# A change to a kernel

A Trainium2 kernel in Tile. Each change is traced through the code before it is run; then its result is given, and at the end why.

## The inputs

From the reference program:

~~~python
D_MODEL = 2048
BATCH = 1
SEQ = 512
DEPTH = 1
DEC_BATCH = 8
DEC_SEQ = 16
PAST_LEN = 512
CHUNK = 64
QBLOCK = 128
HEAD_DIM = 128
SB_HEADS = 6
BAND_HEADS = 6
MEM_HEADS = 4
SB_WIDTH = SB_HEADS * HEAD_DIM
BAND_WIDTH = BAND_HEADS * HEAD_DIM
MEM_WIDTH = MEM_HEADS * HEAD_DIM
N_MEM = 256
BAND_LEFT_CHUNKS = 8
BAND_ROWS = BAND_LEFT_CHUNKS * CHUNK
MAX_REL = 256
IN_WIDTH = 4 * SB_WIDTH + 4 * BAND_WIDTH + 2 * MEM_WIDTH + 3 * D_MODEL
RMS_EPS = 1e-6
NEG_INF = -1e30
kernel_name = "sandwich_gated_stickbreak_chunkband_stream_step"
_drawn_inputs = setup_inputs
def setup_inputs(seed: int = 0) -> dict:
    key = jax.random.key(seed)
    ks = jax.random.split(key, 24)
    nrm = lambda k, shape, scale: jax.random.normal(k, shape, jnp.float32) * scale
    band_rows = min(BAND_ROWS, PAST_LEN)
    return {
        'x_prompt': nrm(ks[0], (BATCH, SEQ, D_MODEL), 1.0),
        'x_sample': nrm(ks[1], (DEC_BATCH, DEC_SEQ, D_MODEL), 1.0),
        'cache_sb_k': nrm(ks[2], (DEPTH, DEC_BATCH, PAST_LEN, SB_HEADS, HEAD_DIM), 1.0),
        'cache_sb_v': nrm(ks[3], (DEPTH, DEC_BATCH, PAST_LEN, SB_HEADS, HEAD_DIM), 1.0),
        'cache_band_k': nrm(ks[4], (DEPTH, DEC_BATCH, band_rows, BAND_HEADS, HEAD_DIM), 1.0),
        'cache_band_v': nrm(ks[5], (DEPTH, DEC_BATCH, band_rows, BAND_HEADS, HEAD_DIM), 1.0),
        'cache_mem_k': nrm(ks[6], (DEPTH, DEC_BATCH, N_MEM, MEM_HEADS, HEAD_DIM), 1.0),
        'cache_mem_v': nrm(ks[7], (DEPTH, DEC_BATCH, N_MEM, MEM_HEADS, HEAD_DIM), 1.0),
        'mem_prompt': nrm(ks[8], (BATCH, N_MEM, D_MODEL), 1.0),
        'g_pre': 1.0 + nrm(ks[9], (DEPTH, D_MODEL), 0.02),
        'w_in': nrm(ks[10], (DEPTH, D_MODEL, IN_WIDTH), D_MODEL ** -0.5),
        'rel_bias': nrm(ks[11], (DEPTH, BAND_HEADS, 2 * MAX_REL + 1), 0.1),
        'g_mem': 1.0 + nrm(ks[12], (DEPTH, D_MODEL), 0.02),
        'w_mem_kv': nrm(ks[13], (DEPTH, D_MODEL, 2 * MEM_WIDTH), D_MODEL ** -0.5),
        'w_up_sb': nrm(ks[14], (DEPTH, SB_WIDTH, D_MODEL), SB_WIDTH ** -0.5),
        'w_up_band': nrm(ks[15], (DEPTH, BAND_WIDTH, D_MODEL), BAND_WIDTH ** -0.5),
        'w_up_mem': nrm(ks[16], (DEPTH, MEM_WIDTH, D_MODEL), MEM_WIDTH ** -0.5),
        'w_out': nrm(ks[17], (DEPTH, D_MODEL, D_MODEL), D_MODEL ** -0.5),
        'g_post': 1.0 + nrm(ks[18], (DEPTH, D_MODEL), 0.02),
    }
def setup_inputs(seed=0):
    import zlib
    import numpy as np
    out = dict(_drawn_inputs(seed))
    spreads = {}
    factors = {'rel_bias': 4.855, 'g_mem': 2.902, 'g_post': 4.021}
    for name, (base, spread) in spreads.items():
        noise = np.random.default_rng([zlib.crc32(name.encode()), seed]).standard_normal(out[name].shape)
        drawn = base * np.exp(spread * noise) if base else spread * noise
        out[name] = __import__('jax').numpy.asarray(drawn.astype(out[name].dtype))
    for name, factor in factors.items():
        out[name] = (out[name] * factor).astype(out[name].dtype)
    return out
~~~

## The kernel

This version passes the check below. Parts that the changes do not touch are left out, as marked.

~~~python
from contextlib import ExitStack
import concourse.bass as bass
import concourse.tile as tile
from concourse import mybir
from concourse.masks import make_identity
from concourse._compat import with_exitstack
F32 = mybir.dt.float32
F32R = mybir.dt.float32r
AF = mybir.ActivationFunctionType
ALU = mybir.AluOpType
AX = mybir.AxisListType
PSUM = bass.MemoryType.PSUM
DRAM = bass.MemoryType.DRAM
P = 128
D = 2048
KB = D // P
KH = KB // 2
TP = 512
NB = 8
TS = 16
NT = TP + NB * TS
HF = NT // 2
PAST = 512
NMEM = 256
REL = 256
EXT = 656
# ... lines 27 to 35 stand in the diff
    ctx: ExitStack,
    tc: tile.TileContext,
    x_prompt, x_sample, cache_sb_k, cache_sb_v, cache_band_k, cache_band_v,
    cache_mem_k, cache_mem_v, mem_prompt, g_pre, w_in, rel_bias, g_mem, w_mem_kv,
    w_up_sb, w_up_band, w_up_mem, w_out, g_post,
    y_p, y_s, sbk_p, sbv_p, bdk_p, bdv_p, mk_p, mv_p, sbk_s, sbv_s, bdk_s, bdv_s,
# ... lines 42 to 48 stand in the diff
    pw = ctx.enter_context(tc.tile_pool(name="pw", bufs=2))
    const = ctx.enter_context(tc.tile_pool(name="const", bufs=1))
    xs = ExitStack()
    xpool = xs.enter_context(tc.tile_pool(name="xpool", bufs=1, side="right"))
    dpool = ctx.enter_context(tc.tile_pool(name="dpool", bufs=1, space=DRAM))
    ident = const.tile([P, P], F32, name="ident")
    make_identity(nc, ident)
    msb = const.tile([P, P], F32, name="msb")
    nsb = const.tile([P, P], F32, name="nsb")
    xq = [[tuple(xpool.tile([P, KH, HF], F32R, name=f"x{n}{i}{j}") for n in "hl") for j in range(2)] for i in range(2)]
# ... lines 59 to 64 stand in the diff
            return [(t_, prompt[t * P:(t + 1) * P])]
        rows = [32 * (b % 4) + TS * (b // 4) for b in range(NB)]
        return [(t_[r:r + TS], sample[b * TS:(b + 1) * TS]) for b, r in enumerate(rows)]
    def stream_order(ap):
        return ap.rearrange("p (j a i) -> p a j i", a=2, i=TS)
    def split(hi, lo, src):
        ACT.copy(hi, src)
        DVE.tensor_tensor(lo, src, hi.bitcast(F32), op=ALU.subtract)
    class Slab:
        def __init__(self, tiles, step):
            self.tiles, self.step = tiles, step
        def __getitem__(self, at):
            return self.tiles[at[1] // self.step][:, at[1] % self.step]
    def parts_of(srcs, pool=None, bufs=None):
        hs, ls = [], []
        for src in srcs:
            shape = list(src.shape)
            wh = (pool or pw).tile(shape, F32R, tag="wh", name="wh", bufs=bufs or B["wh"])
            wl = (pool or pw).tile(shape, F32R, tag="wl", name="wl", bufs=bufs or B["wl"])
            split(wh, wl, src)
            hs.append(wh)
            ls.append(wl)
        step = srcs[0].shape[1]
        return Slab(hs, step), Slab(ls, step)
    def load_w(src, shape, pool=None, bufs=None):
        raw = pw.tile(shape, F32, tag="wr", name="wr", bufs=B["wr"])
        SP.dma_start(raw, src)
        step = 512 // shape[2]
        return parts_of([raw[:, k:min(k + step, shape[1])] for k in range(0, shape[1], step)], pool, bufs)
# ... lines 94 to 99 left out
        DVE.tensor_tensor(q, r, r, op=ALU.mult)
        DVE.tensor_tensor(q, q, v, op=ALU.mult)
        DVE.tensor_scalar(q, q, -0.5, 1.5, op0=ALU.mult, op1=ALU.add)
        DVE.tensor_tensor(r, r, q, op=ALU.mult)
        return r
    psx = ExitStack()
    ps_acc = psx.enter_context(tc.tile_pool(name="ps_acc", bufs=2, space=PSUM))
    ps_a = psx.enter_context(tc.tile_pool(name="ps_a", bufs=4, space=PSUM))
    def bank(name):
        return ps_a.tile([P, 512], F32, tag="pa", name=name)
    def mm3(out, ah, al, bh, bl, start, stop):
        PE.matmul(out, ah, bh, start=start, stop=False)
        PE.matmul(out, ah, bl, start=False, stop=False)
        PE.matmul(out, al, bh, start=False, stop=stop)
    def proj(w, col, kn, src, acc, half=8):
        for k0 in range(0, kn, half):
            n = min(half, kn - k0)
            wh, wl = load_w(w[k0 * P:(k0 + n) * P, col:col + P].rearrange("(k p) c -> p k c", p=P), [P, n, P])
            for k in range(n):
                bh, bl = src(k0 + k)
                first, last = k0 + k == 0, k0 + k == kn - 1
                for a, b, f, l in ((wh, bh, True, False), (wh, bl, False, False), (wl, bh, False, True)):
                    for s in range(2):
                        PE.matmul(acc[:, s, :HF], a[:, k], b[s],
                                  start=first and f, stop=last and l)
    def x_src(k):
        h, l = ([xq[k // KH][j][n][:, k % KH] for j in range(2)] for n in range(2))
        return h, l
    def new_acc():
        return ps_acc.tile([P, 2, 512], F32, tag="acc", name="acc")
    def halves(t):
        return t.rearrange("p (s n) -> p s n", s=2)
    with ExitStack() as m0:
        pm = m0.enter_context(tc.tile_pool(name="pm", bufs=1))
# ... lines 134 to 148 left out
        tp = bank("tp")
# ... lines 150 to 154 left out
        for k0 in range(0, KB, 2):
            tp = bank("tp").rearrange("p (k n) -> p k n", k=2)
# ... lines 157 to 166 left out
        POOL.affine_select(mtmp, mtmp, pattern=[[-TS, NB], [-1, TS]], compare_op=ALU.is_gt,
                           fill=0.0, base=0, channel_multiplier=1)
        POOL.affine_select(mtmp, mtmp, pattern=[[TS, NB], [0, TS]], compare_op=ALU.is_ge,
                           fill=0.0, base=TS - 1, channel_multiplier=-1)
# ... lines 171 to 178 left out
        def norm_x(t):
# ... lines 180 to 185 left out
            for kg in range(4):
                tp = bank("tp")
# ... lines 188 to 205 left out
        for cb in range(2):
            acc = new_acc()
            for k0 in range(0, KB, 2):
                wh, wl = load_w(w_kv[k0 * P:(k0 + 2) * P, cb * 512:(cb + 1) * 512]
                                .rearrange("(k p) c -> p k c", p=P), [P, 2, 512])
                for kk in range(2):
                    k = k0 + kk
                    for t in range(2):
                        c = slice(t * P, (t + 1) * P)
                        mm3(acc[:, t], mh[:, k, c], ml[:, k, c], wh[:, kk], wl[:, kk], k == 0, k == KB - 1)
                for f in extra.get(cb * 8 + k0 // 2, ()):
                    f()
            kv = pm.tile([P, 2, 512], F32, tag="kv", name="kv")
            for t in range(2):
# ... lines 220 to 227 stand in the diff
        for t in (qm, wTm):
            POOL.memset(t, 0.0)
        return qm, wTm
    def masked(t, lead):
        ap = t[:, 0, 0, 0:TS] if lead else t[:, 0, 0:TS]
        part = list(ap.ap[0])
        n = (lead or 1) * 4
        return bass.AP(tensor=ap.tensor, offset=ap.offset, ap=[part, [64, n], [48, 2], [1, TS]])
    def ext_ap(h, off, dims):
        t = rext_d[h:h + 1, off:off + 1]
        return bass.AP(tensor=t.tensor, offset=t.offset, ap=dims)
    def interleave(*gens):
        gens = list(gens)
        while gens:
            for g in list(gens):
                try:
# ... lines 244 to 317 stand in the diff
                qb = 2 * pair + ql_
                nk = (qb + 1) * P
                n = max(256, nk)
# ... lines 321 to 329 stand in the diff
                        POOL.affine_select(t[:, nk - P:nk], t[:, nk - P:nk], pattern=[[-1, P]],
                                           compare_op=ALU.is_gt, fill=f, base=0, channel_multiplier=1)
                    stick(b, e, nk)
                else:
                    DVE.scalar_tensor_tensor(b[:, :nk], s[:, :nk], SCALE, strip[:, 0:nk][:, ::-1],
                                             op0=ALU.mult, op1=ALU.add)
                    softmax(b[:, :nk], b[:, :nk])
                yield
                tp = bank("tp")
                for kb in range(qb + 1):
                    PE.transpose(tp[:, kb * P:(kb + 1) * P], b[:, kb * P:(kb + 1) * P], ident)
                cc = slice(ql_ * P, (ql_ + 1) * P)
                split(wth[:, :qb + 1, cc], wtl[:, :qb + 1, cc], tp[:, :nk].rearrange("p (k n) -> p k n", n=P))
                yield
            o = bank("o")
            for kb in range(nkb):
                mm3(o[:, :256], vh[:, kb], vl[:, kb], wth[:, kb], wtl[:, kb], kb == 0, kb == nkb - 1)
            c = slice(pair * 256, pair * 256 + 256)
            DVE.tensor_tensor(sg[:, c], o[:, :256], sg[:, c], op=ALU.mult)
            yield
    def stick(b, e, n):
        DVE.tensor_tensor_scan(e[:, 0:n][:, ::-1], e[:, 0:n][:, ::-1], e[:, 0:n][:, ::-1], 1.0,
                               op0=ALU.mult, op1=ALU.bypass)
        DVE.tensor_tensor(b[:, 0:n - 1], b[:, 0:n - 1], e[:, 1:n], op=ALU.mult)
    def softmax(p, s, scale=1.0):
        t = pa.tile([P, 3], F32, tag="sm", name="sm", bufs=4)
        DVE.tensor_reduce(t[:, 0:1], s, op=ALU.max, axis=AX.X, negate=True)
        if scale != 1.0:
            DVE.tensor_scalar(t[:, 0:1], t[:, 0:1], scale, None, op0=ALU.mult)
        ACT.activation(p, s, AF.Exp, bias=t[:, 0:1], scale=scale, accum_out=t[:, 1:2])
        DVE.reciprocal(t[:, 2:3], t[:, 1:2])
# ... lines 361 to 367 stand in the diff
            mm3(s[:, :NMEM], qh[:, c], ql[:, c], kh, kl, True, True)
            b = pa.tile([P, NMEM], F32, tag="b", name="b", bufs=B["b"])
            softmax(b, s[:, :NMEM], SCALE)
            yield
            tp = bank("tp")
            for kb in range(2):
                PE.transpose(tp[:, kb * P:(kb + 1) * P], b[:, kb * P:(kb + 1) * P], ident)
            split(wth[:, :, c], wtl[:, :, c], tp[:, :NMEM].rearrange("p (k n) -> p k n", n=P))
            yield
        o = bank("o")
# ... lines 378 to 385 stand in the diff
        def load_v(b):
# ... lines 387 to 418 stand in the diff
            POOL.tensor_tensor(b[:, TP:], b[:, TP:], msb, op=ALU.mult)
            DVE.tensor_tensor(e[:, TP:], e[:, TP:], nsb, op=ALU.max)
            stick(b, e, NT)
        elif kind == "bd":
            for src, c, st in ((s, slice(0, TP), strips[0]), (s2[:, :P], slice(TP, NT), strips[1])):
                DVE.scalar_tensor_tensor(b[:, c], src, SCALE, st[:, ::-1], op0=ALU.mult, op1=ALU.add)
            softmax(b, b)
        else:
            softmax(b[:, :nc_], s[:, :nc_], SCALE)
# ... lines 428 to 440 stand in the diff
        yield
        steps = [(par, kb) for par in range(2) for kb in range(nkb)]
        if new:
            steps = ["new"] + steps
        for i, st in enumerate(steps):
            for j in range(4):
                if st == "new":
                    l, r = wn[:, 32 * j:32 * j + 32], vn
                else:
                    par, kb = st
                    l, r = wTm[:, kb, j, par * 32:par * 32 + 32], vcs[4 * par + j][:, kb]
                PE.matmul(o[32 * j:32 * j + 32, :P], l, r, start=i == 0, stop=i == len(steps) - 1,
                          tile_position=(0, 32 * j))
# ... lines 454 to 476 stand in the diff
            st3 = pa.tile([P, P], F32, tag="st3", name="st3")
            for bb in range(NB):
                SP.dma_start(st3[bb * TS:(bb + 1) * TS], ext_ap(h, 112, [[1, TS], [0, NB], [1, TS]]))
            for base, cm, step in ((TS - P, 1, TS), (P - 1, -1, -TS)):
# ... lines 481 to 625 stand in the diff
        r = po.tile([P, NT], F32, tag="or", name="or", bufs=2)
        SP.dma_start(r, osg_d[i])
        hh = po.tile([P, NT], F32R, tag="oh", name="oh")
        ll = po.tile([P, NT], F32R, tag="ol", name="ol")
        split(hh, ll, r)
        return hh, ll
    def o_src(k):
        return [[t[:, j * HF:(j + 1) * HF] for j in range(2)] for t in parts[k]]
    def up(i):
        w_up, nh, i0 = branches[i // KB]
# ... lines 636 to 639 left out
        sig = po.tile([P, NT], F32, tag="sig", name="sig")
        SP.dma_start(sig, sig_d[i])
        acc = new_acc()
        proj(w_up[0], j * P, nh, o_src, acc)
        if i < KB:
            DVE.tensor_tensor(halves(merged[:, j]), acc[:, :, :HF], halves(sig), op=ALU.mult)
        else:
            DVE.tensor_tensor(halves(sig), acc[:, :, :HF], halves(sig), op=ALU.mult)
# ... lines 648 to 658 stand in the diff
    SP.dma_start(gpb, g_post[0:1, :].to_broadcast([P, D]))
    yt = [py.tile([P, D], F32, name=f"yt{t}") for t in range(5)]
    ssq = py.tile([P, 5, 4], F32, name="ssq")
    for cb in range(4):
        cs = slice(cb * 512, (cb + 1) * 512)
        accs = [ps_y.tile([P, 512], F32, tag="ya", name="ya") for _ in range(5)]
        def w_slab(k0, *where):
            return load_w(w_o[k0 * P:(k0 + 2) * P, cs].rearrange("(k p) c -> p k c", p=P), [P, 2, 512], *where)
        def mm(t, k0, wh, wl):
# ... lines 668 to 677 left out
        for k0 in range(0, KB - 2 * late, 2):
            wh, wl = w_slab(k0)
# ... lines 680 to 715 left out
def kernel(**inputs):
# ... lines 717 to 721 left out
    for name in _INS:
        a = np.ascontiguousarray(inputs[name])
        arrays[f"in_{name}_dram"] = a
        args.append(nc.dram_tensor(f"in_{name}_dram", a.shape, mybir.dt.from_np(a.dtype), kind="ExternalInput").ap())
    for i, shape in enumerate(_OUTS):
        args.append(nc.dram_tensor(f"out_{i}_dram", shape, F32, kind="ExternalOutput").ap())
# ... lines 728 to 731 left out
~~~

## The check

Each version is built for the chip and then run in the instruction-level simulator with its race detector on. The run must end, and the outputs must be finite and agree with the reference within bounds. A version can fail by a data race, a semaphore race, a deadlock, NaN or inf, wrong values, a read of memory that it has not written, or a refusal by the build. The simulator fills memory that was never written with NaN and refuses most reads of bytes that still belong to an earlier tile. Tile gives a tile its slot at its first write; tiles of one tag take their slots in the order in which the code first writes them, while other ready work may be reordered; a deadlock over slots is found when the kernel is built.

## Change 1, to the kernel above

~~~diff
--- before.py
+++ after.py
@@ -27,9 +27,10 @@
 EPS = 1e-6
 NEG = -1e30
 SCALE = 128.0 ** -0.5
-B = dict(wr=3, wh=4, wl=4, kc=2, kt=4, vc=8, sg=3, b=1, e=1, raw=1, q=1, k=1, v=1, wt=1)
+B = dict(wr=3, wh=4, wl=4, kc=3, kt=3, vc=6, sg=3, b=2, q=2, v=1, wt=1, nat=1)
 LATE = 4
 FIRST = 4
+LAST = 24
 C_SB, C_BD, C_MM, C_GATE = 0, 3072, 6144, 7168
 @with_exitstack
 def stream_step_kernel(
@@ -42,7 +43,6 @@
 ):
     nc = tc.nc
     PE, ACT, DVE, POOL, SP = nc.tensor, nc.scalar, nc.vector, nc.gpsimd, nc.sync
-    KQ = SP
     x_p = x_prompt[0]
     x_s = x_sample.rearrange("b t d -> (b t) d")
     w_in, w_kv, w_o = w_in[0], w_mem_kv[0], w_out[0]
@@ -59,6 +59,10 @@
     rext_d = dpool.tile([6, EXT], F32, name="rext_d")
     kv_d = dpool.tile([NMEM, 1024], F32, name="kv_d")
     osg_d = [dpool.tile([P, NT], F32, name=f"osg_d{i}") for i in range(16)]
+    b12_d = [dpool.tile([P, KH, HF], F32, name=f"b12_d{i}") for i in range(2)]
+    sg_d = [dpool.tile([P, NT], F32, name=f"sg_d{i}") for i in range(16)]
+    q_d, k_d, v_d = ([tuple(dpool.tile([P, TP], F32, name=f"{n}{c}_d{i}") for c in "hl")
+                      + (dpool.tile([P, P], F32, name=f"{n}s_d{i}"),) for i in range(m)] for n, m in (("q", 16), ("k", 12), ("v", 12)))
     sig_d = [dpool.tile([P, NT], F32, name=f"sig_d{i}") for i in range(3 * KB)]
     def blocks(t_, prompt, sample, t):
         if t < 4:
@@ -220,8 +224,221 @@
                 ACT.activation(kv[:, t], acc[:, t], AF.Copy, scale=mr[t])
             POOL.dma_start((mk_p, mv_p)[cb].rearrange("l b (t p) h e -> p (l b t) (h e)", p=P), kv)
             POOL.dma_start(kv_d[:, cb * 512:(cb + 1) * 512].rearrange("(t p) c -> p t c", p=P), kv)
-    br = ExitStack()
-    stg = br.enter_context(tc.tile_pool(name="stg", bufs=3))
+    def operand(n, pool):
+        return tuple(pool.tile([P, KH, HF], F32R, name=f"t{c}{n}") for c in "hl")
+    def put_sig(i, sig):
+        ACT.dma_start(sig_d[i], sig)
+    gs = ExitStack()
+    stg = xs.enter_context(tc.tile_pool(name="stg", bufs=4))
+    tpool = gs.enter_context(tc.tile_pool(name="tpool", bufs=1, reuse_waits="tile"))
+    b11, b12, b21, b22 = xq[0][0], xq[0][1], xq[1][0], xq[1][1]
+    def gate(i):
+        acc = new_acc()
+        proj(w_in, C_GATE + i * P, KB, x_src, acc)
+        sig = stg.tile([P, NT], F32, tag="o", name="sig")
+        ACT.activation(halves(sig), acc[:, :, :HF], AF.Sigmoid)
+        put_sig(i, sig)
+    for d, t in zip(b12_d, b12):
+        ACT.dma_start(d, t.bitcast(F32))
+    t1, t2, t4 = (operand(n, tpool) for n in (1, 2, 4))
+    t3 = b12
+    sw = gs.enter_context(tc.tile_pool(name="sw", bufs=1, reuse_waits="tile"))
+    def flat():
+        return sw.tile([P, TP], F32, tag="nat", name="nat", bufs=B["nat"])
+    def whole(q, k, t):
+        DVE.tensor_tensor(t, q[0][:, k].bitcast(F32), q[1][:, k].bitcast(F32), op=ALU.add)
+        return t
+    def minus(to, k, a, b):
+        DVE.tensor_tensor(b, a, b, op=ALU.subtract)
+        split(to[0][:, k], to[1][:, k], b)
+    def sums(k):
+        r = stg.tile([P, NT], F32, tag="o", name="r")
+        r0, r1 = r[:, :HF], r[:, HF:]
+        r2 = flat()[:, :HF]
+        whole(b11, k, r0), whole(b12, k, r1), whole(b22, k, r2)
+        minus(t1, k, r1, r0)
+        minus(t2, k, r2, r0)
+        minus(t4, k, whole(b21, k, r1), r0)
+    for i in range(FIRST):
+        gate(i)
+        for k in range(KH * i // FIRST, KH * (i + 1) // FIRST):
+            sums(k)
+    def sums3():
+        for k in range(KH):
+            r = stg.tile([P, NT], F32, tag="o", name="r")
+            minus(t3, k, whole(b22, k, r[:, :HF]), whole(b12, k, r[:, HF:]))
+    psx.close()
+    psb = ExitStack()
+    ps_q = psb.enter_context(tc.tile_pool(name="ps_q", bufs=8, space=PSUM, reuse_waits="tile"))
+    def qbank(name):
+        return ps_q.tile([P, 512], F32, tag="q", name=name)
+    def load_quads(col):
+        raws = []
+        for h in range(2):
+            for c in range(2):
+                pool, n = ((pw, "wr"), (sw, "wr2"))[c]
+                t = pool.tile([P, 4, 2 * P], F32, tag=n, name=n, bufs=B["wr"])
+                r = (h * KH + c * 4) * P
+                last = SP.dma_start(t, w_in[r:r + 4 * P, col:col + 2 * P].rearrange("(k p) c -> p k c", p=P))
+                raws.append(t)
+        with tc.issue_after(last.ins if hasattr(last, "ins") else last):
+            cut_keys(7)
+        return [[[raws[2 * h + c][:, :, b * P:(b + 1) * P] for c in range(2)] for h in range(2)] for b in range(2)]
+    def pieces(t):
+        return [t[:, 4 * c:4 * c + 4] for c in range(2)]
+    LO, HI = slice(0, HF), slice(HF, NT)
+    class Gate:
+        def __init__(self, i):
+            self.i = i
+        def part(self, o, c, src):
+            ACT.activation(o[:, c], src, AF.Sigmoid)
+        def whole(self, o):
+            ACT.activation(o, o, AF.Sigmoid)
+        def done(self, o, q):
+            put_sig(self.i, o)
+    class Silu:
+        def __init__(self, to):
+            self.to = to
+        def part(self, o, c, src):
+            t = sw.tile([P, HF], F32, tag="sm", name="sm")
+            ACT.activation(t, src, AF.Sigmoid)
+            DVE.tensor_tensor(o[:, c], src, t, op=ALU.mult)
+        def whole(self, o):
+            for c in (LO, HI):
+                self.part(o, c, o[:, c])
+        def done(self, o, q):
+            SP.dma_start(self.to, o)
+    def two_parts(o, to):
+        h = flat()
+        split(h.bitcast(F32R), o.bitcast(F32R), o)
+        ACT.dma_start(to[0], h)
+        SP.dma_start(to[1], o)
+    class Queries:
+        def __init__(self, to):
+            self.to = to
+        def part(self, o, c, src):
+            if src.tensor is not o.tensor:
+                ACT.copy(o[:, c], src)
+        def whole(self, o):
+            pass
+        def done(self, o, q):
+            q.dma_start(self.to[2], o[:, TP:])
+            two_parts(o[:, :TP], self.to)
+    def natural_new(o, outs):
+        ns = sw.tile([P, P], F32, tag="ns", name="ns")
+        POOL.tensor_copy(ns.rearrange("p (a j i) -> p a j i", a=2, i=TS), stream_order(o[:, TP:]))
+        t = qbank("tn")
+        PE.transpose(t[:, :P], ns, ident)
+        new = sw.tile([P, P], F32, tag="new", name="new")
+        ACT.copy(new, t[:, :P])
+        ACT.dma_start(outs, new)
+        return ns, new
+    class Keys(Queries):
+        def __init__(self, to, outp, outs):
+            self.to, self.outp, self.outs = to, outp, outs
+        def done(self, o, q):
+            nat = flat()
+            DVE.transpose(nat, o[:, :TP])
+            for a in range(4):
+                SP.dma_start(self.outp[:, 32 * a:32 * a + 32].rearrange("(c i) j -> i c j", i=32),
+                             nat[32 * a:32 * a + 32].rearrange("p (c j) -> p c j", j=32))
+            ns, _ = natural_new(o, self.outs)
+            ACT.dma_start(self.to[2], ns)
+            two_parts(o[:, :TP], self.to)
+    class Values(Keys):
+        def done(self, o, q):
+            t0 = qbank("t0")
+            for t in range(4):
+                PE.transpose(t0[:, t * P:(t + 1) * P], o[:, t * P:(t + 1) * P], ident)
+            nat = o[:, :TP]
+            ACT.copy(nat, t0)
+            ACT.dma_start(self.outp.rearrange("(t p) e -> p t e", p=P), nat.rearrange("p (t e) -> p t e", t=4))
+            _, new = natural_new(o, self.outs)
+            ACT.dma_start(self.to[2], new)
+            two_parts(nat, self.to)
+    def comb(eng, a, b, op):
+        t = sw.tile([P, KH, P], F32, tag="ws", name="ws", bufs=3)
+        for c, o in enumerate(pieces(t)):
+            eng.tensor_tensor(o, a[c], b[c], op=op)
+        return pieces(t)
+    def product(bank_, w, x, first):
+        wh, wl = parts_of(w)
+        for k in range(KH):
+            for n, (a, b) in enumerate(((wh, x[0]), (wh, x[1]), (wl, x[0]))):
+                PE.matmul(bank_, a[:, k], b[:, k], start=first and k == 0 and n == 0, stop=k == KH - 1 and n == 2,
+                          skip_group_check=not first)
+    def add(t, q):
+        DVE.tensor_tensor(t, t, q, op=ALU.add)
+    def block_pair(col, e0, e1, before_t3=lambda: None):
+        (a11, a12), (a21, a22) = load_quads(col)
+        o0, o1 = (stg.tile([P, NT], F32, tag="o", name="o") for _ in range(2))
+        s1 = comb(POOL, a21, a22, ALU.add)
+        s2 = comb(POOL, s1, a11, ALU.subtract)
+        s3 = comb(POOL, a11, a21, ALU.subtract)
+        qa, qb = qbank("qa")[:, :HF], qbank("qb")[:, :HF]
+        product(qa, a11, b11, True)
+        ACT.copy(o0[:, LO], qa)
+        product(qb, a12, b21, True)
+        add(o0[:, LO], qb)
+        product(qa, s2, t2, False)
+        ACT.copy(o0[:, HI], qa)
+        qc = qbank("qc")[:, :HF]
+        product(qc, s1, t1, True)
+        ACT.copy(o1[:, HI], qc)
+        s4 = s2
+        for a, b in zip(a12, s2):
+            POOL.tensor_tensor(b, a, b, op=ALU.subtract)
+        product(qc, s4, b22, False)
+        add(o0[:, HI], qc)
+        before_t3()
+        product(qa, s3, t3, False)
+        add(o1[:, HI], qa)
+        e0.whole(o0)
+        e0.done(o0, SP)
+        product(qa, a22, t4, False)
+        e1.part(o1, HI, o1[:, HI])
+        e1.part(o1, LO, qa)
+        e1.done(o1, ACT)
+    def tokens(t):
+        return t.rearrange("l b t h e -> (l b t) h e")
+    caches = [(cache_sb_k, h) for h in range(6)] + [(cache_band_k, h) for h in range(6)] \
+        + [(cache_mem_k, h) for h in range(4)]
+    kx_d, cuts = [], []
+    for i, (t, h) in enumerate(caches):
+        n = t.shape[2]
+        kx_d.append([dpool.tile([P, 2 * n], F32, name=f"kx{i}_{b}") for b in range(NB // 2)])
+        cuts += [(kx_d[i][b], t[0, 2 * b:2 * b + 2, :, h], a) for b in range(NB // 2) for a in range(4)]
+    cuts = cuts[-64:] + cuts[:-64]
+    def cut_keys(n):
+        for to, src, a in cuts[:n]:
+            SP.dma_start(to[32 * a:32 * a + 32].rearrange("p (c i) -> p c i", i=32),
+                         src[:, :, 32 * a:32 * a + 32].rearrange("b (c j) i -> j (b c) i", j=32))
+        del cuts[:n]
+    jobs = []
+    for h in range(0, 4, 2):
+        jobs.append((C_MM + 512 + h * P, *(Silu(sg_d[12 + g]) for g in (h, h + 1))))
+        jobs.append((C_MM + h * P, *(Queries(q_d[12 + g]) for g in (h, h + 1))))
+    for c0, i0, (kp, vp, ks, vs) in ((C_SB, 0, (sbk_p, sbv_p, sbk_s, sbv_s)), (C_BD, 6, (bdk_p, bdv_p, bdk_s, bdv_s))):
+        for h in range(0, 6, 2):
+            hs = (h, h + 1)
+            jobs.append((c0 + 2304 + h * P, *(Silu(sg_d[i0 + g]) for g in hs)))
+            jobs.append((c0 + 1536 + h * P, *(Values(v_d[i0 + g], tokens(vp)[:, g], tokens(vs)[:, g]) for g in hs)))
+            jobs.append((c0 + h * P, *(Queries(q_d[i0 + g]) for g in hs)))
+            jobs.append((c0 + 768 + h * P, *(Keys(k_d[i0 + g], tokens(kp)[:, g], tokens(ks)[:, g]) for g in hs)))
+    for i in range(FIRST, 3 * KB - LAST, 2):
+        jobs.append((C_GATE + i * P, Gate(i), Gate(i + 1)))
+    for n, job in enumerate(jobs):
+        block_pair(*job, *([sums3] if n == 0 else []))
+    gs.close()
+    psb.close()
+    for t, d in zip(b12, b12_d):
+        SP.dma_start(t.bitcast(F32), d)
+    psc = ExitStack()
+    ps_g = psc.enter_context(tc.tile_pool(name="ps_c", bufs=3, space=PSUM, reuse_waits="tile"))
+    ps_s = psc.enter_context(tc.tile_pool(name="ps_s", bufs=2, space=PSUM, reuse_waits="tile"))
+    ps_a = psc.enter_context(tc.tile_pool(name="ps_d", bufs=3, space=PSUM, reuse_waits="tile"))
+    def sbank(name):
+        return ps_s.tile([P, 512], F32, tag="ps", name=name)
     def zero_padded(nkb):
         qm = pa.tile([P, 4, 64], F32, name="qm")
         wTm = pa.tile([P, nkb, 4, 64], F32, name="wTm")
@@ -244,74 +461,29 @@
                     next(g)
                 except StopIteration:
                     gens.remove(g)
-    def head_q(w, col, need_new=True):
-        acc = new_acc()
-        proj(w_in, col, KB, x_src, acc)
-        qh = pa.tile([P, TP], F32R, tag="qh", name="qh", bufs=B["q"])
-        ql = pa.tile([P, TP], F32R, tag="ql", name="ql", bufs=B["q"])
-        for d, c in ((slice(0, HF), acc[:, 0, :HF]), (slice(HF, TP), acc[:, 1, :TP - HF])):
-            split(qh[:, d], ql[:, d], c)
-        qs = acc[:, 1, HF - P:HF]
-        qr = None
-        if need_new:
-            qr = pa.tile([P, P], F32, tag="qr", name="qr")
-            ACT.copy(qr, qs)
+    def head_split(src, name, shape, bufs):
+        h, l = (pa.tile(shape, F32R, tag=name + n, name=name + n, bufs=bufs) for n in "hl")
+        split(h, l, src)
+        return h, l
+    def query(qs):
         DVE.tensor_copy(masked(qm, 0), qs.rearrange("p (j a i) -> p j a i", j=4, a=2))
-        return qh, ql, qr
-    def natural_new(src, outs, name):
-        ns = pa.tile([P, P], F32, tag=name + "T", name=name + "T")
-        POOL.tensor_copy(ns.rearrange("p (a j i) -> p a j i", a=2, i=TS), stream_order(src[:, TP:]))
-        new = pa.tile([P, P], F32, tag=name, name=name)
-        t1 = bank("t1")
-        PE.transpose(t1[:, :P], ns, ident)
-        ACT.copy(new, t1[:, :P])
-        POOL.dma_start(outs, new)
-        return new, ns
-    def head_k(col, outp, outs):
-        acc = new_acc()
-        proj(w_in, col, KB, x_src, acc)
-        kr = pa.tile([P, NT], F32, tag="rawT", name="kr", bufs=B["raw"])
-        ACT.copy(halves(kr), acc[:, :, :HF])
-        kh = pa.tile([P, TP], F32R, tag="kh", name="kh", bufs=B["k"])
-        kl = pa.tile([P, TP], F32R, tag="kl", name="kl", bufs=B["k"])
-        split(kh, kl, kr[:, :TP])
-        nat = pa.tile([P, TP], F32, tag="nat", name="natk")
-        DVE.transpose(nat, kr[:, :TP])
-        for a in range(4):
-            KQ.dma_start(outp[:, 32 * a:32 * a + 32].rearrange("(c i) j -> i c j", i=32),
-                         nat[32 * a:32 * a + 32].rearrange("p (c j) -> p c j", j=32))
-        _, kn = natural_new(kr, outs, "kn")
-        return kn, kh, kl
-    def head_v(col, outp, outs):
-        acc = new_acc()
-        proj(w_in, col, KB, x_src, acc)
-        vt = pa.tile([P, NT], F32, tag="rawT", name="vt", bufs=B["raw"])
-        ACT.copy(halves(vt), acc[:, :, :HF])
-        nat = pa.tile([P, 4, P], F32, tag="nat", name="nat")
-        t0 = bank("t0")
-        for t in range(4):
-            PE.transpose(t0[:, t * P:(t + 1) * P], vt[:, t * P:(t + 1) * P], ident)
-        DVE.tensor_copy(nat, t0.rearrange("p (t n) -> p t n", t=4))
-        POOL.dma_start(outp.rearrange("(t p) e -> p t e", p=P), nat)
-        vn, _ = natural_new(vt, outs, "vn")
-        vh = pa.tile([P, 4, P], F32R, tag="vh", name="vh", bufs=B["v"])
-        vl = pa.tile([P, 4, P], F32R, tag="vl", name="vl", bufs=B["v"])
-        split(vh, vl, nat)
-        return vn, vh, vl
-    def head_g(col):
-        acc = new_acc()
-        proj(w_in, col, KB, x_src, acc)
+    def load_two(d, n, bufs):
+        t = [pa.tile([P, TP], F32R, tag=n + c, name=n + c, bufs=bufs) for c in "hl"]
+        t.append(pa.tile([P, P], F32, tag=n + "s", name=n + "s", bufs=2))
+        for to, src in zip(t, d):
+            SP.dma_start(to.bitcast(F32), src)
+        return (t[0], t[1]), t[2]
+    def load_gate(i):
         sg = pa.tile([P, NT], F32, tag="sg", name="sg", bufs=B["sg"])
-        ACT.activation(halves(sg), acc[:, :, :HF], AF.Sigmoid)
-        DVE.tensor_tensor(halves(sg), acc[:, :, :HF], halves(sg), op=ALU.mult)
+        SP.dma_start(sg, sg_d[i])
         return sg
-    def w_tiles():
-        return (pa.tile([P, 1024], F32R, tag="wth", name="wth", bufs=B["wt"]), pa.tile([P, 1024], F32R, tag="wtl", name="wtl", bufs=B["wt"]))
+    def w_tiles(nkb, n):
+        return (pa.tile([P, nkb, n], F32R, tag=f"wt{c}{nkb}", name="wt" + c) for c in "hl")
     def causal_prompt(q, k, v, sg, kind, strip):
         qh, ql, kh, kl, vh, vl = *q, *k, *v
         for pair in (1, 0):
             nkb = 2 * pair + 2
-            wth, wtl = (t.rearrange("p (k n) -> p k n", n=256) for t in w_tiles())
+            wth, wtl = w_tiles(nkb, 256)
             POOL.memset(wth[:, nkb - 1, 0:P].bitcast(F32), 0.0)
             POOL.memset(wtl[:, nkb - 1, 0:P].bitcast(F32), 0.0)
             for ql_ in (1, 0):
@@ -321,9 +493,9 @@
                 c = slice(qb * P, (qb + 1) * P)
                 s = bank("s")
                 mm3(s[:, :n], qh[:, c], ql[:, c], kh[:, :n], kl[:, :n], True, True)
-                b = pa.tile([P, NT], F32, tag="b", name="b", bufs=B["b"])
+                b = pa.tile([P, TP], F32, tag="b", name="b", bufs=B["b"])
                 if kind == "sb":
-                    e = pa.tile([P, NT], F32, tag="e", name="e", bufs=B["e"])
+                    e = pa.tile([P, TP], F32, tag="e", name="e", bufs=B["b"])
                     ACT.activation(b[:, :nk], s[:, :nk], AF.Sigmoid, scale=SCALE)
                     ACT.activation(e[:, :nk], s[:, :nk], AF.Sigmoid, scale=-SCALE)
                     for t, f in ((b, 0.0), (e, 1.0)):
@@ -361,7 +533,7 @@
         DVE.tensor_scalar(p, p, t[:, 2:3], None, op0=ALU.mult)
     def mem_prompt_att(q, k, v, sg):
         qh, ql, kh, kl, vh, vl = *q, *k, *v
-        wth, wtl = (t.rearrange("p (k n) -> p k n", n=512) for t in w_tiles())
+        wth, wtl = (t.rearrange("p k n -> p (k n)").rearrange("p (k n) -> p k n", n=512) for t in w_tiles(4, 256))
         for qb in range(4):
             c = slice(qb * P, (qb + 1) * P)
             s = bank("s")
@@ -378,8 +550,8 @@
         for kb in range(2):
             mm3(o, vh[:, kb], vl[:, kb], wth[:, kb], wtl[:, kb], kb == 0, kb == 1)
         DVE.tensor_tensor(sg[:, :TP], o, sg[:, :TP], op=ALU.mult)
-    def sample_att(ck, cv, qr, kr, vn, sg, kind, strips):
-        nkb = ck.shape[1] // P
+    def sample_att(kx, cv, qr, kr, vn, sg, kind, strips):
+        nkb = cv.shape[1] // P
         nc_ = nkb * P
         new = kind != "mm"
         vcs = {}
@@ -387,32 +559,27 @@
             t = pa.tile([P, nkb, P], F32, tag="vc", name="vc", bufs=B["vc"])
             SP.dma_start(t, cv[b].rearrange("(k p) e -> p k e", p=P))
             return t
-        def load_k(b):
-            t = pa.tile([P, 2 * nc_ // 32, 32], F32, tag="kc", name="kc", bufs=B["kc"])
-            for a in range(4):
-                SP.dma_start(t[32 * a:32 * a + 32],
-                             ck[b:b + 2, :, 32 * a:32 * a + 32].rearrange("b (c j) i -> j (b c) i", j=32))
-            return t.rearrange("p c i -> p (c i)")
-        s = bank("s")
+        s = sbank("s")
         for par in range(2):
-            kts = []
-            for j in range(0, 4, 2):
-                kc = load_k(4 * par + j)
-                for h in range(2):
+            for j0 in range(0, 4, 2):
+                kts = []
+                for j in (j0, j0 + 1):
+                    st = 4 * par + j
+                    kc = pa.tile([P, nc_], F32, tag="kc", name="kc", bufs=B["kc"])
+                    SP.dma_start(kc, kx[st // 2][:, st % 2 * nc_:(st % 2 + 1) * nc_])
                     kt = pa.tile([P, nc_], F32, tag="kt", name="kt", bufs=B["kt"])
-                    DVE.transpose(kt, kc[:, h * nc_:(h + 1) * nc_])
+                    DVE.transpose(kt, kc)
                     kts.append(kt)
-                    yield
-            for j in range(4):
-                PE.matmul(s[32 * j:32 * j + 32, :nc_], qm[:, j, par * 32:par * 32 + 32], kts[j],
-                          start=par == 0, stop=par == 1, tile_position=(0, 32 * j))
-            yield
-        b = pa.tile([P, NT if new else nc_], F32, tag="b", name="b", bufs=B["b"])
+                for j, kt in zip((j0, j0 + 1), kts):
+                    PE.matmul(s[32 * j:32 * j + 32, :nc_], qm[:, j, par * 32:par * 32 + 32], kt,
+                              start=par == 0, stop=par == 1, tile_position=(0, 32 * j))
+                yield
+        b = pa.tile([P, NT if new else nc_], F32, tag="bs", name="bs")
         if new:
-            s2 = bank("s2")
+            s2 = sbank("s2")
             PE.matmul(s2[:, :P], qr, kr, start=True, stop=True)
         if kind == "sb":
-            e = pa.tile([P, NT], F32, tag="e", name="e", bufs=B["e"])
+            e = pa.tile([P, NT], F32, tag="es", name="es")
             for src, c in ((s, slice(0, TP)), (s2[:, :P], slice(TP, NT))):
                 ACT.activation(b[:, c], src, AF.Sigmoid, scale=SCALE)
                 ACT.activation(e[:, c], src, AF.Sigmoid, scale=-SCALE)
@@ -428,13 +595,13 @@
         yield
         for b_ in range(NB):
             vcs[b_] = load_v(b_)
-        tp = bank("tp")
+        tp = sbank("tp")
         for kb in range(nkb):
             PE.transpose(tp[:, kb * P:(kb + 1) * P], b[:, kb * P:(kb + 1) * P], ident)
         ACT.copy(masked(wTm, nkb), tp[:, :nc_].rearrange("p (j a i) -> p j a i", a=2, i=TS))
-        o = bank("o")
+        o = sbank("o")
         if new:
-            t2 = bank("t2")
+            t2 = sbank("t2")
             PE.transpose(t2[:, :P], b[:, TP:], ident)
             wn = pa.tile([P, P], F32, tag="wn", name="wn")
             DVE.tensor_copy(wn, t2[:, :P])
@@ -454,23 +621,19 @@
         on = pa.tile([P, P], F32, tag="on", name="on")
         ACT.copy(on, o[:, :P])
         yield
-        t3 = bank("t3")
+        t3 = sbank("t3")
         PE.transpose(t3[:, :P], on, ident)
         DVE.tensor_tensor(sg[:, TP:], t3[:, :P], sg[:, TP:], op=ALU.mult)
-    def spill(osg, i):
-        POOL.dma_start(osg_d[i], osg)
-    def tokens(t):
-        return t.rearrange("l b t h e -> (l b t) h e")
     def causal_head(i):
-        kind, h, c0 = ("sb", i, C_SB) if i < 6 else ("bd", i - 6, C_BD)
-        ck, cv = ((cache_sb_k, cache_sb_v), (cache_band_k, cache_band_v))[i // 6]
-        kp, vp, ks, vs = ((sbk_p, sbv_p, sbk_s, sbv_s), (bdk_p, bdv_p, bdk_s, bdv_s))[i // 6]
-        strip, strips = None, None
+        kind, h = ("sb", i) if i < 6 else ("bd", i - 6)
+        cv = (cache_sb_v, cache_band_v)[i // 6]
+        strip = None
         if kind == "bd":
-            strip = pa.tile([P, 512], F32, tag="strip", name="strip")
+            strip = pa.tile([P, 512], F32, tag="e", name="strip", bufs=B["b"])
             SP.dma_start(strip, ext_ap(h, 0, [[1, P], [1, 512]]))
             POOL.memset(strip[0:64, 0:64], NEG)
-            st1 = pa.tile([P, 512], F32, tag="st1", name="st1")
+        def sample_strips():
+            st1 = pa.tile([P, 512], F32, tag="es", name="st1")
             for bb in range(NB):
                 SP.dma_start(st1[bb * TS:(bb + 1) * TS], ext_ap(h, 128, [[1, TS], [1, 512]]))
             st2 = pa.tile([P, P], F32, tag="st2", name="st2")
@@ -481,145 +644,71 @@
                 POOL.affine_select(st3, st3, pattern=[[step, NB], [0, TS]], compare_op=ALU.is_ge,
                                    fill=NEG, base=base, channel_multiplier=cm)
             POOL.tensor_copy(st2.rearrange("p (a j i) -> p a j i", a=2, i=TS), stream_order(st3))
-            strips = (st1, st2)
-        sg = head_g(c0 + 2304 + h * P)
-        vn, vh, vl = head_v(c0 + 1536 + h * P, tokens(vp)[:, h], tokens(vs)[:, h])
-        qh, ql, qr = head_q(w_in, c0 + h * P)
-        kr, kh, kl = head_k(c0 + 768 + h * P, tokens(kp)[:, h], tokens(ks)[:, h])
-        interleave(
-            causal_prompt((qh, ql), (kh, kl), (vh, vl), sg, kind, strip),
-            sample_att(ck[0, :, :, h], cv[0, :, :, h], qr, kr, vn, sg, kind, strips))
-        spill(sg, i)
+            return st1, st2
+        sg = load_gate(i)
+        (q, qs), (k, kn), (v, vn) = (load_two(d[i], n, B[c]) for d, n, c in ((q_d, "q", "q"), (k_d, "k", "q"), (v_d, "v", "v")))
+        v = tuple(t.rearrange("p (t e) -> p t e", t=4) for t in v)
+        def sample():
+            query(qs)
+            yield from sample_att(kx_d[i], cv[0, :, :, h], qs, kn, vn, sg, kind, sample_strips() if kind == "bd" else None)
+            POOL.dma_start(osg_d[i], sg)
+        return causal_prompt(q, k, v, sg, kind, strip), sample()
     def mem_head(h):
-        vn = pa.tile([P, 2, P], F32, tag="nat", name="vnm")
-        kn = pa.tile([P, 2, P], F32, tag="rawT", name="knm", bufs=B["raw"])
+        i = 12 + h
+        kv = pa.tile([P, 2, 2, P], F32, tag="es", name="kvm")
+        kn, vn = kv[:, 0], kv[:, 1]
         for t, o in ((kn, 0), (vn, 512)):
             SP.dma_start(t, kv_d[:, o + h * P:o + (h + 1) * P].rearrange("(t p) e -> p t e", p=P))
-        vh = pa.tile([P, 2, P], F32R, tag="vh", name="vh", bufs=B["v"])
-        vl = pa.tile([P, 2, P], F32R, tag="vl", name="vl", bufs=B["v"])
-        split(vh, vl, vn)
-        sg = head_g(C_MM + 512 + h * P)
-        qh, ql, _ = head_q(w_in, C_MM + h * P, need_new=False)
+        sg = load_gate(i)
+        q, qs = load_two(q_d[i], "q", B["q"])
+        v = head_split(vn, "v", [P, 2, P], B["v"])
         tp = bank("tp")
         for t in range(2):
             PE.transpose(tp[:, t * P:(t + 1) * P], kn[:, t], ident)
-        kh = pa.tile([P, NMEM], F32R, tag="kh", name="kh", bufs=B["k"])
-        kl = pa.tile([P, NMEM], F32R, tag="kl", name="kl", bufs=B["k"])
-        split(kh, kl, tp[:, :NMEM])
-        interleave(
-            mem_prompt_att((qh, ql), (kh, kl), (vh, vl), sg),
-            sample_att(cache_mem_k[0, :, :, h], cache_mem_v[0, :, :, h], None, None, None, sg, "mm", None))
-        spill(sg, 12 + h)
+        k = head_split(tp[:, :NMEM], "k", [P, NMEM], B["q"])
+        def sample():
+            query(qs)
+            yield from sample_att(kx_d[i], cache_mem_v[0, :, :, h], None, None, None, sg, "mm", None)
+            POOL.dma_start(osg_d[i], sg)
+        return mem_prompt_att(q, k, v, sg), sample()
+    def late_gate(i):
+        acc = [ps_g.tile([P, 512], F32, tag="g", name="g")[:, :HF] for _ in range(2)]
+        for k0 in (8, 0):
+            wh, wl = load_w(w_in[k0 * P:(k0 + 8) * P, C_GATE + i * P:C_GATE + (i + 1) * P]
+                            .rearrange("(k p) c -> p k c", p=P), [P, 8, P])
+            for k4 in (0, 4):
+                for s in range(2):
+                    for k in range(k4, k4 + 4):
+                        h, l = x_src(k0 + k)
+                        for n, (a, b) in enumerate(((wh, h), (wh, l), (wl, h))):
+                            PE.matmul(acc[s], a[:, k], b[s], start=(k0, k, n) == (8, 0, 0), stop=(k0, k, n) == (0, 7, 2))
+        sig = stg.tile([P, NT], F32, tag="o", name="sig")
+        for s, c in enumerate((LO, HI)):
+            ACT.activation(sig[:, c], acc[s], AF.Sigmoid)
+        put_sig(i, sig)
+    def last_on_pe():
+        return next(i for i in reversed(nc.cur_bb.bb.instructions) if i.engine == PE.engine)
+    heads = [("mm", h) for h in range(4)] + [("sb", h) for h in range(6)] + [("bd", h) for h in range(6)]
     with tc.tile_pool(name="att", bufs=1, reuse_waits="tile") as pa:
         qm, wTm = zero_padded(4)
-        for h in range(6):
-            causal_head(h)
-            causal_head(6 + h)
-    gs = ExitStack()
-    tpool = gs.enter_context(tc.tile_pool(name="tpool", bufs=1, reuse_waits="tile"))
-    b11, b12, b21, b22 = xq[0][0], xq[0][1], xq[1][0], xq[1][1]
-    def operand(n, pool):
-        return tuple(pool.tile([P, KH, HF], F32R, name=f"t{c}{n}") for c in "hl")
-    def whole(q, k, name):
-        t = tpool.tile([P, HF], F32, tag=name, name=name)
-        DVE.tensor_tensor(t, q[0][:, k].bitcast(F32), q[1][:, k].bitcast(F32), op=ALU.add)
-        return t
-    def minus(to, k, a, b):
-        DVE.tensor_tensor(b, a, b, op=ALU.subtract)
-        split(to[0][:, k], to[1][:, k], b)
-    def put_sig(i, sig):
-        ACT.dma_start(sig_d[i], sig)
-    def gate(i):
-        acc = new_acc()
-        proj(w_in, C_GATE + i * P, KB, x_src, acc)
-        sig = stg.tile([P, NT], F32, tag="sig", name="sig")
-        ACT.activation(halves(sig), acc[:, :, :HF], AF.Sigmoid)
-        put_sig(i, sig)
-    t1, t2 = operand(1, tpool), operand(2, tpool)
-    def sums(k):
-        r0, r1, r2 = whole(b11, k, "r0"), whole(b12, k, "r1"), whole(b22, k, "r2")
-        minus(t1, k, r1, r0)
-        minus(t2, k, r2, r0)
-    with tc.tile_pool(name="attm", bufs=1, reuse_waits="tile") as pa:
-        qm, wTm = zero_padded(2)
-        for h in range(4):
-            mem_head(h)
-        for i in range(FIRST):
-            gate(i)
-        for k in range(KH):
-            sums(k)
-    tpool2 = gs.enter_context(tc.tile_pool(name="tpool2", bufs=1, reuse_waits="tile"))
-    t3, t4 = b12, operand(4, tpool2)
-    for to, x, y in ((t3, b22, b12), (t4, b21, t2)):
-        for k in range(KH):
-            n = k % 2
-            minus(to, k, whole(x, k, "r2"), whole(y, k, f"r{n}"))
-    sw = gs.enter_context(tc.tile_pool(name="sw", bufs=1, reuse_waits="tile"))
-    def load_quads(col):
-        raws = []
-        for h in range(2):
-            for c in range(2):
-                pool, n = ((pw, "wr"), (sw, "wr2"))[c]
-                t = pool.tile([P, 4, 2 * P], F32, tag=n, name=n, bufs=B["wr"])
-                r = (h * KH + c * 4) * P
-                SP.dma_start(t, w_in[r:r + 4 * P, col:col + 2 * P].rearrange("(k p) c -> p k c", p=P))
-                raws.append(t)
-        return [[[raws[2 * h + c][:, :, b * P:(b + 1) * P] for c in range(2)] for h in range(2)] for b in range(2)]
-    def pieces(t):
-        return [t[:, 4 * c:4 * c + 4] for c in range(2)]
-    def gate_pair(i):
-        (a11, a12), (a21, a22) = load_quads(C_GATE + i * P)
-        def comb(eng, a, b, op):
-            t = sw.tile([P, KH, P], F32, tag="ws", name="ws", bufs=3)
-            for c, o in enumerate(pieces(t)):
-                eng.tensor_tensor(o, a[c], b[c], op=op)
-            return pieces(t)
-        def product(bank_, w, x, first):
-            wh, wl = parts_of(w)
-            for k in range(KH):
-                for n, (a, b) in enumerate(((wh, x[0]), (wh, x[1]), (wl, x[0]))):
-                    PE.matmul(bank_, a[:, k], b[:, k], start=first and k == 0 and n == 0, stop=k == KH - 1 and n == 2,
-                              skip_group_check=not first)
-        def half():
-            return bank("q")[:, :HF]
-        o0, o1 = (stg.tile([P, NT], F32, tag="sig", name="sig") for _ in range(2))
-        lo, hi = slice(0, HF), slice(HF, NT)
-        def add(t, q):
-            DVE.tensor_tensor(t, t, q, op=ALU.add)
-        s1 = comb(POOL, a21, a22, ALU.add)
-        s2 = comb(POOL, s1, a11, ALU.subtract)
-        s3 = comb(POOL, a11, a21, ALU.subtract)
-        qa, qb = half(), half()
-        product(qa, a11, b11, True)
-        ACT.copy(o0[:, lo], qa)
-        product(qb, a12, b21, True)
-        add(o0[:, lo], qb)
-        product(qa, s2, t2, False)
-        ACT.copy(o0[:, hi], qa)
-        qc = half()
-        product(qc, s1, t1, True)
-        ACT.copy(o1[:, hi], qc)
-        s4 = s2
-        for a, b in zip(a12, s2):
-            POOL.tensor_tensor(b, a, b, op=ALU.subtract)
-        product(qc, s4, b22, False)
-        add(o0[:, hi], qc)
-        product(qa, s3, t3, False)
-        add(o1[:, hi], qa)
-        ACT.activation(o0, o0, AF.Sigmoid)
-        put_sig(i, o0)
-        product(qa, a22, t4, False)
-        ACT.activation(o1[:, hi], o1[:, hi], AF.Sigmoid)
-        ACT.activation(o1[:, lo], qa, AF.Sigmoid)
-        put_sig(i + 1, o1)
-    for i in range(FIRST, 3 * KB, 2):
-        gate_pair(i)
-    gs.close()
+        before = ()
+        for i, (kind, h) in enumerate(heads + [(None, None)]):
+            mark = last_on_pe()
+            now = mem_head(h) if kind == "mm" else causal_head(h + 6 * (kind == "bd")) if kind else ()
+            interleave(*now[:1], *before)
+            before = now[1:]
+            with tc.issue_after(mark):
+                for n in range(LAST * i // 17, LAST * (i + 1) // 17):
+                    late_gate(3 * KB - LAST + n)
+    psc.close()
     xs.close()
+    psd, br = ExitStack(), ExitStack()
+    ps_acc = psd.enter_context(tc.tile_pool(name="ps_e", bufs=4, space=PSUM, reuse_waits="tile"))
     gpool = ctx.enter_context(tc.tile_pool(name="gpool", bufs=1, side="right", reuse_waits="tile"))
+    gh, gl = (gpool.tile([P, KB, NT], F32R, name=n) for n in ("gh", "gl"))
     pm = br.enter_context(tc.tile_pool(name="mraw", bufs=1, reuse_waits="tile"))
-    po = br.enter_context(tc.tile_pool(name="osgp", bufs=6, reuse_waits="tile"))
     merged = pm.tile([P, KB, NT], F32, name="merged")
+    po = br.enter_context(tc.tile_pool(name="osgp", bufs=7, reuse_waits="tile"))
     branches = ((w_up_sb, 6, 0), (w_up_band, 6, 6), (w_up_mem, 4, 12))
     parts = {}
     def load_o(i):
@@ -648,11 +737,11 @@
             POOL.tensor_tensor(merged[:, j], merged[:, j], sig, op=ALU.add)
     for i in range(3 * KB):
         up(i)
-    gh, gl = (gpool.tile([P, KB, NT], F32R, name=n) for n in ("gh", "gl"))
-    for j in range(KB):
-        split(gh[:, j], gl[:, j], merged[:, j])
+        if i >= 2 * KB:
+            j = i % KB
+            split(gh[:, j], gl[:, j], merged[:, j])
     br.close()
-    psx.close()
+    psd.close()
     py = ctx.enter_context(tc.tile_pool(name="py", bufs=1, reuse_waits="tile"))
     ps_y = ctx.enter_context(tc.tile_pool(name="ps_y", bufs=8, space=PSUM, reuse_waits="tile"))
     gpb = py.tile([P, D], F32, name="gpb")
~~~

### Trace

1. The diff, hunk by hunk.
 - `B`: kc=3, kt=3, vc=6, b=2, q=2, v=1, nat=1. Keys e, raw and k go. `LAST = 24` is added and `KQ` goes.
 - DRAM tiles `b12_d`, `sg_d`, `q_d`, `k_d`, `v_d` are new.
 - A paired-column phase now stands ahead of attention and also makes the head projections: pools `stg` (tag "o", 4), `tpool`, `sw`, `ps_q` (8 banks); `sums`, `sums3`, `block_pair`; emitters Gate, Silu, Queries, Keys, Values; `cut_keys` into `kx_d`.
 - PSUM for attention becomes 3+2+3 banks.
 - Heads load from DRAM. Prompt of head i runs beside sample of head i-1, and 24 late gates run between.
 - The tail uses `ps_e` (4 tiles of two banks), `osgp` with 7, and splits `merged` inside the loop.

2. SBUF in the paired phase, in bytes per partition. `pw`: wr 3×4096, wh 4×2048, wl 4×2048 = 28672. `xpool`: 8×10240 = 81920. `stg`: 4×2560 = 10240. `tpool`: 6×10240 = 61440. `sw`: nat 2048, wr2 12288, sm 1280, ns 512, new 512, ws 12288 = 28928. Sum 211200. Printed `const` tiles add 1536: 212736, against 208 KiB = 212992. The Trainium skill's SBUF page gives that figure as approximate. Little remains for `const` tiles on lines left out, so this fits on printed lines but cannot be fully closed.

3. The other phases. Attention: 28672+81920+10240 = 120832. `att`: sg 7680, q 9216, k 9216, v 5120, wt 8192+4096, b and e 8192, bs and es 5120, sm 128, kc and kt 12288, vc 12288, wn, on, st2, st3 2048, qm and wTm 5120 = 88704. Total 209536, plus 1536 = 211072. Tail: 28672, gh and gl 81920, merged 40960, or 5120, oh and ol 35840, sig 17920 = 210432, the same as the passing tail with six buffers and `stg` still open. Both fit the printed budget. PSUM comes to 8 banks in every phase.

4. Pool nesting. `stg` is on the left under `xs`; `gs` holds `tpool` then `sw`, closed before `att` opens. `xs.close()` pops `stg`, then `xpool` on the right. `gpool` takes the right afterwards. The order is last in, first out.

5. Is `b12` lost too early? `b12_d` is filled first; `gate(0..3)` and all eight `sums(k)` read `b12` before `sums3`. For one k: r0 becomes b12-b11 (t1), then b22-(b12-b11) (t2), then r1 is rewritten with b21 and r0 becomes b21-t2 (t4). These are the old operands. `sums3` runs in job 0 ahead of `product(qa, s3, t3, False)`, and no product in `block_pair` names `b12`. Late gates need it again: `SP.dma_start(t.bitcast(F32), d)` restores both halves into the same tiles, ordered after the t3 readers.

6. Tag "o" with 4 slots: in job 0, o0 and o1 are written before `before_t3()`, leaving two for the r tiles of `sums3`. Tag "nat" with one slot: in `Keys.done`, nat is read by four DMAs, then `two_parts` writes h, and nothing that frees nat depends on h. No cycle.

7. `block_pair` keeps the old products. qa is started with a11·b11, read, extended by s2·t2, s3·t3 and a22·t4; qc starts with s1·t1. Both continue without start in their own banks, and transposes use other `ps_q` banks. The skill's PSUM page limits the clearing by a start to its own bank and quadrants, so t0 and tn cannot disturb qa.

8. Emitters. Silu multiplies PSUM `src` by an SBUF tile: one PSUM input. `two_parts` writes hi to h, then lo over `o` in place; the DMAs follow. In `Values.done`, `ACT.copy(nat, t0)` overwrites o[:, :TP] after the four transposes read it, and `natural_new` reads only o[:, TP:]. Keys stores ns as the old kn; Values stores new as the old vn. `Queries.part` copies only the PSUM half, since o1[:, HI] is in place. DMAs carry F32 on both sides, so SP and ACT do not cast.

9. Jobs: 4 for memory, 24 for heads, 10 for gates 4..23, so 38. Cuts: 16×16 = 256, and 38×7 = 266, so every `kx_d` block is written. A cut puts K[32c+j, 32a+i] at row 32a+j, column 32c+i; (b c) merges since the batch stride is n/32 times the c stride. The 32×32 transpose then yields kt[32a+i, 32c+j], as before. `st // 2` and `st % 2` select the batch.

10. vc has 6 slots for 8 loads issued up front. Is that a deadlock? Tile 6 needs vc0 freed; vc0's last reader is par 0, kb 3, and every par 0 step comes before par 1 and reads only vcs[0..3]. Tile 7 follows vc1 alike. The new-token step needs no vc. It closes.

11. kt has 3 slots for two at a time. `ps_s` has 2: first writes run s, s2, tp, t2, o, t3. tp follows the reads of s and s2; o waits for the copy of t2 into `wn` (in a memory head, for the copy of tp into `wTm`); at most two are needed at once. `ps_d` has 3 for s, tp, o. `ps_c` has 3 for two halves of a late gate.

12. Head overlap. qs, kn, vn stay live into the next iteration and have 2 slots; vh and vl have 1, and their reader, the prompt, has ended. sg needs 2 of 3. es passes from kvm to e to st1 with each reader earlier in the code. `query(qs)` runs inside the sample generator, after the previous sample's reads of `qm`. `wTm` with four blocks serves memory heads through its first two, and the zero gaps are never overwritten.

13. Late gates: start at (8,0,0), stop at (0,7,2), once per half; LAST*i//17 for i 0..16 covers 24..47. With gates 0..3 and 4..23 all 48 `sig_d` are written. `mark` is an earlier PE instruction, so its edges form no cycle. Whether `nc.cur_bb` lists it at trace time rests on the builder.

14. In the tail, `split(gh[:, j], gl[:, j], merged[:, j])` follows the third branch's add for that j. Attention slots, banks and indices have closed.

15. No printed line leads to a fault. The riskiest new access is the late gates' read of `b12`, closed by the restoring DMA from `b12_d`. The remaining doubts are the small margin of step 2 and the rounding of q, k and v through the seven-product form, which three-pass split products keep small. The forecast is a pass, with a space refusal as the main alternative.

Verdict before the run: it passes the check (chance of passing: 77 in 100).

### Result

The version passed the check. It also gave the right result on a Trainium2 chip.

## Why change 1 passed

A near version produced NaN or inf:

~~~text
NonfiniteError: kx10_1_1678 has 65536 nan elements, 100%
~~~

From that version to this one:

~~~diff
--- before.py
+++ after.py
@@ -283,5 +283,5 @@
                 raws.append(t)
         with tc.issue_after(last.ins if hasattr(last, "ins") else last):
-            cut_keys(6)
+            cut_keys(7)
         return [[[raws[2 * h + c][:, :, b * P:(b + 1) * P] for c in range(2)] for h in range(2)] for b in range(2)]
     def pieces(t):
~~~

The place that could most easily break is the count of key cuts. `cuts` holds 16 heads × 4 pair blocks × 4 quarters = 256. `load_quads` runs once per job, and there are 4 + 24 + 10 = 38 jobs. `cut_keys(7)` can therefore issue 266, so every `kx_d` tile is filled before the attention heads read it, with a margin of 10.

With `cut_keys(6)` only 228 run. `cuts = cuts[-64:] + cuts[:-64]` puts the memory heads first. The remaining 164 fill heads 0 to 9 (160 cuts) and the four quarters of block 0 of head 10. The other 28 are never issued: blocks 1 to 3 of head 10, and all of head 11.

The message names `kx10_1`, the first unwritten block. Its 65536 elements are the 128 × 512 slice that one `SP.dma_start(kc, kx[st // 2]...)` reads, all NaN.

The deciding rule comes from the code's arithmetic and from the check's statement that memory never written holds NaN. In the kernel before the change `load_k` read the cache input directly, so there was no scratch to leave unfilled. The chip result of the near version is not run.

The trace in hindsight. The forecast was right. Step 9 decided it: 16×16 = 256 cuts against 38×7 = 266. It also checked the block and quarter layout.

The space sums recount to 211200, 209536 and 210432.

Step 15 names the restored `b12` as the riskiest access, while the near version broke at the count that step 9 had already closed.

Step 2 rested on `const` tiles left out, and step 13 on how the builder lists instructions. The pass settles both for this build, and the chip run settles the rounding doubt of step 15.

To carry over. When a change spreads a list of scratch-filling DMAs over a loop, multiply the number issued per trip by the number of trips and compare it with the list's length. If it falls short, follow the list's order to the first block left unwritten.
